# A change to a kernel

A Trainium2 kernel in raw Bass. Each change is traced through the code before it is run; then its result is given, and at the end why.

## The inputs

From the reference program:

~~~python
D_MODEL = 1024
BATCH = 1
SEQ = 256
DEPTH = 1
CHUNK = 64
Q_BLOCK = 128
EPS = 1e-6
D_ATTN = D_MODEL // 2
HEAD_DIM = 64
N_HEADS = D_ATTN // HEAD_DIM
N_IDX_HEADS = 4
IDX_DIM = 64
TOPK_MAX = 256
D_POOL = D_MODEL // 2
POOL_WINDOWS = (2, 4, 8, 16)
N_POOL_GROUPS = len(POOL_WINDOWS)
POOL_GROUP_DIM = D_POOL // N_POOL_GROUPS
N_BRANCH = 2
N_EXPERTS = 32
TOP_K_EXPERTS = 4
D_EXPERT = D_MODEL
SWIGLU_LIMIT = 7.0
SWIGLU_ALPHA = 1.702
_WIDTHS = (D_ATTN, D_ATTN, D_ATTN, N_IDX_HEADS * IDX_DIM, IDX_DIM, N_IDX_HEADS, D_POOL, N_BRANCH * D_MODEL)
D_IN_PROJ = sum(_WIDTHS)
SPLIT_OFFSETS = tuple(int(v) for v in np.cumsum(_WIDTHS)[:-1])
kernel_name = "hybrid_dsa_pool_moe_block"
_drawn_inputs = setup_inputs
def setup_inputs(seed: int = 0) -> dict:
    key = jax.random.key(seed)
    ks = jax.random.split(key, 20)
    f32 = jnp.float32
    nrm = lambda k, shape, s: jax.random.normal(k, shape, f32) * s
    return {
        "x": nrm(ks[0], (BATCH, SEQ, D_MODEL), 1.0),
        "attn_norm_g": 1.0 + nrm(ks[1], (DEPTH, D_MODEL), 0.05),
        "w_in": nrm(ks[2], (DEPTH, D_MODEL, D_IN_PROJ), D_MODEL ** -0.5),
        "q_norm_g": 1.0 + nrm(ks[3], (DEPTH, HEAD_DIM), 0.05),
        "k_norm_g": 1.0 + nrm(ks[4], (DEPTH, HEAD_DIM), 0.05),
        "pool_w": nrm(ks[5], (DEPTH, N_POOL_GROUPS, POOL_GROUP_DIM, POOL_GROUP_DIM), POOL_GROUP_DIM ** -0.5),
        "pool_b": nrm(ks[6], (DEPTH, D_POOL), 0.02),
        "pool_scale": 1.0 + nrm(ks[7], (DEPTH, D_POOL), 0.05),
        "w_branch_attn": nrm(ks[8], (DEPTH, D_ATTN, D_MODEL), D_ATTN ** -0.5),
        "w_branch_pool": nrm(ks[9], (DEPTH, D_POOL, D_MODEL), D_POOL ** -0.5),
        "w_out": nrm(ks[10], (DEPTH, D_MODEL, D_MODEL), D_MODEL ** -0.5),
        "ffn_norm_g": 1.0 + nrm(ks[11], (DEPTH, D_MODEL), 0.05),
        "router_w": nrm(ks[12], (DEPTH, D_MODEL, N_EXPERTS), D_MODEL ** -0.5),
        "router_b": nrm(ks[13], (DEPTH, N_EXPERTS), 0.01),
        "expert_w1": nrm(ks[14], (DEPTH, N_EXPERTS, D_MODEL, 2 * D_EXPERT), D_MODEL ** -0.5),
        "expert_b1": nrm(ks[15], (DEPTH, N_EXPERTS, 2 * D_EXPERT), 0.02),
        "expert_w2": nrm(ks[16], (DEPTH, N_EXPERTS, D_EXPERT, D_MODEL), D_EXPERT ** -0.5),
        "expert_b2": nrm(ks[17], (DEPTH, N_EXPERTS, D_MODEL), 0.02),
    }
def setup_inputs(seed=0):
    import zlib
    import numpy as np
    out = dict(_drawn_inputs(seed))
    spreads = {}
    factors = {'q_norm_g': 4.13, 'k_norm_g': 3.072, 'expert_b1': 5.503, 'expert_b2': 6.362}
    for name, (base, spread) in spreads.items():
        noise = np.random.default_rng([zlib.crc32(name.encode()), seed]).standard_normal(out[name].shape)
        drawn = base * np.exp(spread * noise) if base else spread * noise
        out[name] = __import__('jax').numpy.asarray(drawn.astype(out[name].dtype))
    for name, factor in factors.items():
        out[name] = (out[name] * factor).astype(out[name].dtype)
    return out
~~~

## The kernel

This version passes the check below. Parts that the changes do not touch are left out, as marked.

~~~python
from contextlib import ExitStack
import concourse.bass as bass
# ... lines 3 to 9 stand in the diff
P = 128
BANK = 512
EPS = 1e-6
CHUNK = 64
TOPK_MAX = 256
POOL_WINDOWS = (2, 4, 8, 16)
SWIGLU_LIMIT = 7.0
SWIGLU_ALPHA = 1.702
TOP_EXPERTS = 4
NOT_SELECTED = -1.0e30
INADMISSIBLE = -1.0e38
TAKEN = -3.0e38
SLOTS = 64
FIRST_SLOTS = 64
def block_kernel(nc, x, attn_norm_g, w_in, q_norm_g, k_norm_g, pool_w, pool_b, pool_scale,
                 w_branch_attn, w_branch_pool, w_out, ffn_norm_g, router_w, router_b,
                 expert_w1, expert_b1, expert_w2, expert_b2, out):
    _, T, D = x.shape
    HD = q_norm_g.shape[1]
    DA = w_branch_attn.shape[1]
    H = DA // HD
    G = len(POOL_WINDOWS)
    E = router_w.shape[2]
    FE = expert_w2.shape[2]
    IH, ID = 4, 64
    TT = T // P
    KD = D // P
    KA = DA // P
    TOPK = min(TOPK_MAX, T // 4)
    KEYS = [P * (tt + 1) for tt in range(TT)]
    KEY_AT = [0, KEYS[0]]
    KEYS_ALL = sum(KEYS)
    COL_IQ = 3 * DA
    COL_IK = COL_IQ + IH * ID
    COL_IW = COL_IK + ID
    COL_U = COL_IW + IH
    COL_G = COL_U + DA
    W_IDX = COL_U - COL_IQ
    assert T == 2 * P and D == 1024 and DA == BANK and HD == 64 and FE == D and E == 32
    assert P % CHUNK == 0 and 2 * CHUNK == P and TOPK == CHUNK
    (B_IDX, B_K, B_Q, B_V, B_U, B_G0) = range(6)
    B_WA, B_WP, B_WO = B_G0 + 4, B_G0 + 5, B_G0 + 6
    N_BLOCKS = B_WO + 2
    POSITIONS = 6
    RING = 10
    CHUNK_N = 4096
    W1_ROWS, W2_ROWS = CHUNK_N // (2 * FE), CHUNK_N // D
    W1_CHUNKS, W2_CHUNKS = KD // W1_ROWS, KD // W2_ROWS
    CHUNKS = E * (W1_CHUNKS + W2_CHUNKS)
    SLOT_ORDER = (1, 9, 2, 3, 4, 6, 7, 8, 5, 0)
    with ExitStack() as ctx:
        def sb(name, shape, dt=F32):
            return ctx.enter_context(nc.sbuf_tensor(name, shape, dt))
        def sem(name):
            return ctx.enter_context(nc.semaphore(name))
# ... lines 65 to 86 left out
        xs = sb("xs", [P, TT, D])
        xn = sb("xn", [P, TT, D])
        work = sb("work", [P, 8, BANK])
# ... lines 90 to 92 left out
        uT = xn[:, 0, :].rearrange("p (g t) -> p g t", g=G)
        sumT = xn[:, 1, :].rearrange("p (g t) -> p g t", g=G)
        mergedT = [xn[:, tt, :].rearrange("p (k t) -> p k t", k=KD) for tt in range(TT)]
        x1T = work[:, 1:5].rearrange("p a (b t) -> p a b t", b=4)
# ... lines 97 to 103 stand in the diff
        bias_pick = sb("bias_pick", [P, SLOTS])
        mod_e = sb("mod_e", [P, E])
        b1_rows = sb("b1_rows", [P, BANK])
        ident = sb("ident", [P, P])
# ... lines 108 to 115 stand in the diff
        gain_rows = sb("gain_rows", [8, P])
        vec_rows = sb("vec_rows", [10, P])
        vecs = sb("vecs", [P, 26])
        V_G1, V_PB, V_PS, V_QK, V_G2 = 0, 8, 12, 16, 18
        pool_wsb = sb("pool_wsb", [P, G, P])
        inv_count = sb("inv_count", [P, G, 16])
        top8 = sb("top8", [P, TT, 8])
        stats = sb("stats", [P, 2, 4 * TT])
        head_ss = sb("head_ss", [P, 2 * TT, H])
        eps = sb("eps", [P, 1])
        neg_max = sb("neg_max", [P, TT, H])
        iw = sb("iw", [P, TT, IH])
        max_l = sb("max_l", [P, TT, H])
        den = sb("den", [P, TT, H])
# ... lines 130 to 143 stand in the diff
        bank = [ctx.enter_context(nc.psum_tensor(f"bank{i}", [P, BANK], F32)) for i in range(8)]
        acc = bank[0:4]
        ps_gate, ps_lin, ps_out, ps_gather = bank[4:8]
        x_in = [sem(f"x_in{i}") for i in range(TT)]
        small_in = sem("small_in")
# ... lines 149 to 155 stand in the diff
            gate_ps gate_sb probT_ps probT_sb attn_ps attn_ok attnT_ps attnT_sb diff_ok
            pooled_ps pooled_sb branch_ps merge_ok mergedT_ps mergedT_sb out_ps x1_ok x1_rms
            x1T_ps x1T_act x1T_dve rw_ok logits2_ps rt_top rt_exp rt_ok weight_ok logits2_read weightT_ps weightT_sb first_pick place_ps
            place_ok most_ok result_dve result_act stored bias_ok""".split()
        s = {n: sem(n) for n in names}
# ... lines 161 to 168 stand in the diff
        block = ctx.enter_context(nc.Block())
        class Chain:
            def __init__(self, eng, step):
                self.eng, self.step, self.n = eng, step, 0
            def link(self, ins):
                self.n += 1
                ins.then_inc(self.step, 1)
                self.eng.wait_ge(self.step, self.n)
        def at_block(i):
            return ring[:, i % POSITIONS, :]
        def block_w(i, width, rows=KD):
# ... lines 180 to 190 left out
        PROB_AT = {u: BANK * j + P * i for j, job in enumerate(PROB_JOBS) for i, u in enumerate(job)}
# ... lines 192 to 194 left out
        def w2_chunk(e, c):
            return (e + 1) * (W1_CHUNKS + W2_CHUNKS) + (W1_CHUNKS - W2_CHUNKS if e < E - 1 else -W2_CHUNKS) + c
        W1_LAST = [w1_chunk(e, W1_CHUNKS - 1) for e in range(E)]
        W2_LAST = [w2_chunk(e, W2_CHUNKS - 1) for e in range(E)]
        def chunk_slot(n):
            return ring[:, SLOT_ORDER[n % RING], :]
        def chunk_landed(n):
            return chunk_in[n % RING], 16 * (n // RING + 1)
# ... lines 203 to 205 left out
        def w2_dram(e, c):
            rows = W2_ROWS * P
            return expert_w2[0][bass.ds(e, 1), c * rows:(c + 1) * rows, :].rearrange("a (p k) n -> p (a k n)", p=P)
        def every(ap, step, j):
            at = j // step * step * P
            return ap[:, at:at + step * P].rearrange("p (n k) -> p k n", k=step)[:, j % step, :]
# ... lines 212 to 218 left out
        def gather_first(pe, tt):
            for k in range(KD):
                at = (k % 4) * P + (k // 4) * SLOTS
                mm = pe.matmul(ps_gather[:, at:at + SLOTS], every(xn[:, tt, :], W1_ROWS, k), pick[:, tt, :],
                               start=(tt == 0 and k == 0), stop=(tt == TT - 1), skip_group_check=True)
            return mm
        def transpose_rows(pe):
# ... lines 226 to 234 stand in the diff
                dst = (ps_gate, ps_lin)[q // 2][SLOTS * (q % 2):SLOTS * (q % 2 + 1), :]
                rows = slice(E * q, E * (q + 1))
                mm = pe.matmul(dst, bias_pick[rows, :], b1_rows[rows, :], start=first, stop=not first, skip_group_check=True)
            return mm
        def up(pe, w, c, bias_first=True):
            for a in range(W1_ROWS):
                k = c * W1_ROWS + a
                at = (k % 4) * P + (k // 4) * SLOTS
                for q in range(4):
                    dst = (ps_gate, ps_lin)[q // 2][SLOTS * (q % 2):SLOTS * (q % 2 + 1), :]
                    col = a * 2 * FE + q * BANK
                    mm = pe.matmul(dst, hTe[:, at:at + SLOTS], w[:, col:col + BANK],
                                   start=(k == 0 and not bias_first), stop=(k == KD - 1 and bias_first), skip_group_check=True)
            return mm
# ... lines 249 to 252 left out
        def down(pe, w, c, rows=range(W2_ROWS)):
            for a in rows:
                k = c * W2_ROWS + a
                at = (k % 4) * P + (k // 4) * SLOTS
                for half in range(2):
                    col = a * D + half * BANK
                    mm = pe.matmul(ps_out[SLOTS * half:SLOTS * (half + 1), :], actT_e[:, at:at + SLOTS],
                                   w[:, col:col + BANK], start=(k == 0), stop=(k == KD - 1))
            return mm
        def scatter(pe, done=None):
            for tt in range(TT):
                for half in range(2):
                    rows = halves(half)
                    mm = pe.matmul(acc[2 * tt + half][:, :], putT[rows, tt * P:(tt + 1) * P], out_e[rows, :],
                                   start=False, stop=True, skip_group_check=True)
                    if done is not None:
                        mm.then_inc(done, 1)
            return mm
        def build_pick(ids, e):
            for tt in range(TT):
                last = nc.vector.tensor_scalar(pick[:, tt, :], ids[:, 0:SLOTS], place[:, tt, bass.ds(e, 1)], None, ALU.is_equal)
            return last
        def build_put(ids, e):
            for tt in range(TT):
                last = nc.vector.tensor_scalar(put[:, tt, :], ids[:, :], place[:, tt, bass.ds(e, 1)],
                                               weight[:, tt, bass.ds(e, 1)], ALU.is_equal, ALU.mult)
            return last
        def build_bias_pick(e):
            return nc.vector.tensor_copy(bias_pick[:, :], mod_e[:, bass.ds(e, 1)].to_broadcast([P, SLOTS]))
# ... lines 282 to 288 left out
        def _(sp):
            for tt in range(TT):
                sp.dma_start(xs[:, tt, :], x[0, tt * P:(tt + 1) * P, :]).then_inc(x_in[tt], 16)
# ... lines 292 to 298 stand in the diff
                    dst, src = block_w(i, W_IDX), w_in[0][:, COL_IQ:COL_U]
                elif i < B_WA:
                    col = {B_K: DA, B_Q: 0, B_V: 2 * DA, B_U: COL_U}.get(i, COL_G + (i - B_G0) * BANK)
                    dst, src = block_w(i, BANK), w_in[0][:, col:col + BANK]
                elif i == B_WA:
                    dst, src = block_w(i, D, KA), w_branch_attn[0]
                elif i == B_WP:
                    dst, src = block_w(i, D, KA), w_branch_pool[0]
                else:
                    half = i - B_WO
                    dst, src = block_w(i, D, KD // 2), w_out[0][half * D // 2:(half + 1) * D // 2, :]
# ... lines 310 to 343 left out
            for e in range(1, E):
                if e < E - 1:
                    for c in range(W1_CHUNKS):
                        slot_free(w1_chunk(e + 1, c) - RING)
                        load_w1(e + 1, c)
                for c in range(W2_CHUNKS):
                    slot_free(w2_chunk(e, c) - RING)
# ... lines 351 to 360 stand in the diff
                with sp.Fori(0, PASSES) as r:
                    with sp.Fori(0, E) as e:
                        sp.wait_ge(acc_done, (r * E + e) * (2 * TT) + 2 * TT)
                        for c in range(W1_CHUNKS):
                            sp.dma_start(ring[:, c, :], w1_dram(e, c)).then_inc(f_w, 16)
                        for c in range(W2_CHUNKS):
                            sp.dma_start(ring[:, W1_CHUNKS + c, :], w2_dram(e, c)).then_inc(f_w, 16)
            for j in range(2 * TT):
                tt, cols = j // 2, slice((j % 2) * BANK, (j % 2 + 1) * BANK)
# ... lines 370 to 373 left out
        def _(pool):
            chain = Chain(pool, pool_step)
            chain.link(nc.gpsimd.memset(ident[:, :], 0.0))
            nc.gpsimd.affine_select(out=ident[:, :], in_=ident[:, :], compare_op=ALU.not_equal, fill=1.0,
                                    base=0, pattern=[[-1, P]], channel_multiplier=1).then_inc(s["ident_ok"], 1)
            chain.link(nc.gpsimd.memset(ones[:, :], 1.0))
# ... lines 380 to 387 stand in the diff
            for g, w in enumerate(POOL_WINDOWS):
                nc.gpsimd.tensor_scalar_min(inv_count[:, g, :], inv_count[:, g, :], float(w)).then_inc(s["consts"], 1)
            pool.wait_ge(s["uT_sb"], 2)
            pool.wait_ge(s["inv_ok"], 1)
            src = uT
            for j in range(G):
                dst = (sumT, diffT)[j % 2]
# ... lines 395 to 404 left out
        def _(act):
# ... lines 406 to 493 left out
            for b in range(2):
                act.wait_ge(s["pooled_ps"], b + 1)
                for g in (2 * b, 2 * b + 1):
                    chain.link(nc.scalar.activation(pooledT[:, g, :], bank[b][:, (g % 2) * T:(g % 2 + 1) * T], ACT.Identity,
                                                    bias=vecs[:, V_PB + g:V_PB + g + 1]))
                    nc.scalar.activation(pooledT[:, g, :], pooledT[:, g, :], ACT.Copy,
                                         scale=vecs[:, V_PS + g:V_PS + g + 1]).then_inc(s["pooled_sb"], 1)
            sigmoid(3, 1)
            for j in range(2 * TT):
                act.wait_ge(s["mergedT_ps"], j + 1)
                tt, half = j // 2, j % 2
# ... lines 505 to 534 stand in the diff
            def rows_out(e):
                act.wait_ge(gathered, e)
                nc.scalar.copy(rows_e, ps_gather[:, :]).then_inc(rows_ok, 1)
            def actT_out(e):
                act.wait_ge(actT_ps, e + 1)
# ... lines 540 to 546 stand in the diff
            sigmoid_gate(0)
            putT_out(0)
            rows_out(1)
# ... lines 550 to 576 left out
        def _(dve):
            chain = Chain(dve, dve_step)
# ... lines 579 to 581 left out
            for tt in range(TT):
                dve.wait_ge(s["x_rms"], tt + 1)
                chain.link(nc.vector.reciprocal(stats[:, 0, TT + tt:TT + tt + 1], stats[:, 0, TT + tt:TT + tt + 1]))
                nc.vector.tensor_scalar(xn[:, tt, :], xs[:, tt, :], stats[:, 0, TT + tt:TT + tt + 1], None, ALU.mult).then_inc(s["x_norm"], 1)
            dve.wait_ge(s["vec_ok"], 2)
            for tt in range(TT):
                dve.wait_ge(s["xT_ps"], 2 * tt + 1)
# ... lines 589 to 595 stand in the diff
                nc.vector.tensor_reduce(head_ss[:, n, :], heads(squares), AX_X, ALU.add).then_inc(s["kq_ss"], 1)
                dve.wait_ge(s["kq_rms"], n + 1)
                chain.link(nc.vector.reciprocal(head_ss[:, n, :], head_ss[:, n, :]))
                inv = head_ss[:, n, :].rearrange("p (h a) -> p h a", a=1).to_broadcast([P, H, HD])
                nc.vector.tensor_tensor(heads(dst), heads(src), inv, ALU.mult).then_inc(s["kq_norm"], 1)
# ... lines 601 to 652 left out
            for j in range(2 * TT):
                tt, half = j // 2, j % 2
                cols = slice(half * BANK, (half + 1) * BANK)
                g_p = gates[:, tt, D + half * BANK:D + (half + 1) * BANK]
                dve.wait_ge(s["branch_ps"], j + 1)
                nc.vector.tensor_tensor(merged[:, tt, cols], bank[2 + 2 * (j % 2)][:, :], gates[:, tt, cols], ALU.mult).then_inc(dve_step, 1)
# ... lines 659 to 715 stand in the diff
            def glu(e):
                dve.wait_ge(gemm1, e + 1)
                nc.vector.tensor_scalar(gate_e, ps_gate[:, :], SWIGLU_LIMIT, None, ALU.min).then_inc(gate_ok, 1)
                nc.vector.tensor_scalar(lin_e, ps_lin[:, :], SWIGLU_LIMIT, -SWIGLU_LIMIT, ALU.min, ALU.max).then_inc(lin_ok, 1)
                dve.wait_ge(gate_ok, e + 1)
                dve.wait_ge(lin_ok, e + 1)
                nc.vector.scalar_tensor_tensor(out=lin_e, in0=lin_e, scalar=1.0, in1=gate_e, op0=ALU.add,
                                               op1=ALU.mult).then_inc(half_ok, 1)
                dve.wait_ge(half_ok, e + 1)
                dve.wait_ge(sig_ok, e + 1)
# ... lines 726 to 731 stand in the diff
                glu(e)
                if e < E - 1:
                    build_bias_pick(e + 1).then_inc(s["bias_ok"], 1)
                    rows_in(e + 1)
                    if e < E - 2:
                        build_pick(slot_id, e + 2).then_inc(pick_ok, 1)
                    dve.wait_ge(put_ps, e + 1)
                    build_put(slot_id, e + 1).then_inc(put_ok, 1)
            most_reg = dve.value_load(most_i[0:1, 0:1], min_val=0, max_val=T)
            with dve.If(most_reg > FIRST_SLOTS):
                with dve.Fori(0, PASSES) as r:
                    dve.wait_ge(acc_done, r * (2 * TT * E) + 2 * TT)
                    nc.vector.tensor_scalar(slot_fb[:, :], slot_fb[:, :], float(SLOTS), None, ALU.add).then_inc(f_ids, 1)
                    with dve.Fori(0, E) as e:
                        n = r * E + e
                        dve.wait_ge(f_ids, r + 2)
                        dve.wait_ge(acc_done, n * (2 * TT) + 2 * TT)
                        build_bias_pick(e)
                        build_pick(slot_fb, e)
                        build_put(slot_fb, e).then_inc(f_pick, 1)
                        dve.wait_ge(f_rowsT, n + 1)
                        rowsT_out().then_inc(f_hT, 1)
                        dve.wait_ge(f_g1, n + 1)
                        nc.vector.tensor_scalar(gate_e, ps_gate[:, :], SWIGLU_LIMIT, None, ALU.min).then_inc(f_gate, 1)
                        nc.vector.tensor_scalar(lin_e, ps_lin[:, :], SWIGLU_LIMIT, -SWIGLU_LIMIT, ALU.min, ALU.max).then_inc(f_lin, 1)
# ... lines 757 to 768 left out
        def _(pe):
# ... lines 770 to 920 left out
            def transpose_merged(tt):
                for half in range(2):
                    pe.wait_ge(s["merge_ok"], 2 * tt + half + 1)
                    if tt:
                        pe.wait_ge(s["mergedT_sb"], half + 1)
                    else:
                        pe.wait_ge(s["attnT_sb"], TT)
# ... lines 928 to 966 stand in the diff
            branches(3)
# ... lines 968 to 1001 stand in the diff
                    pe.wait_ge(actT_sb, e)
                    up_bias(pe)
                pe.wait_ge(hTe_ok, e + 1)
# ... lines 1005 to 1016 stand in the diff
                pe.wait_ge(put_sb, e + 1)
# ... lines 1018 to 1031 stand in the diff
                for tt in range(TT):
                    mm = gather(pe, tt)
                mm.then_inc(gathered, 1)
            def transpose_act_expert(e):
                pe.wait_ge(glu_ok, e + 1)
                transpose_act(pe).then_inc(actT_ps, 1)
            def transpose_rows_expert(e):
                pe.wait_ge(rows_ok, e)
# ... lines 1040 to 1073 stand in the diff
            most_reg = pe.value_load(most_i[0:1, 0:1], min_val=0, max_val=T)
            with pe.If(most_reg > FIRST_SLOTS):
                with pe.Fori(0, PASSES * E) as n:
                    pe.wait_ge(f_pick, n + 1)
# ... lines 1078 to 1118 left out
~~~

## The check

Each version is built for the chip and then run in the instruction-level simulator with its race detector on. The run must end, and the outputs must be finite and agree with the reference within bounds. A version can fail by a data race, a semaphore race, a deadlock, NaN or inf, wrong values, a read of memory that it has not written, or a refusal by the build. The simulator fills memory that was never written with NaN and refuses most reads of bytes that still belong to an earlier tile.

## Change 1, to the kernel above

~~~diff
--- before.py
+++ after.py
@@ -3,7 +3,6 @@
 from concourse import mybir
 F32 = mybir.dt.float32
 I32 = mybir.dt.int32
-U32 = mybir.dt.uint32
 ALU = mybir.AluOpType
 ACT = mybir.ActivationFunctionType
 AX_X = mybir.AxisListType.X
@@ -97,7 +96,6 @@
         hTe, act_e, gate_e, sig_e, lin_e, actT_e = (work[:, i] for i in range(6))
         out_e, rows_e = work[:, 6], work[:, 7]
         g2_rows = work[0:KD // W1_ROWS, 7, 0:W1_ROWS * P]
-        b2_all = work[0:E, 5:7, :].rearrange("p a n -> p (a n)")
         pick = sb("pick", [P, TT, SLOTS])
         put = sb("put", [P, TT, 2 * SLOTS])
         putT = sb("putT", [P, TT * P])
@@ -108,8 +106,8 @@
         ones = sb("ones", [P, P])
         before = sb("before", [P, P])
         slot_id = sb("slot_id", [P, 2 * SLOTS])
-        expert_id = sb("expert_id", [P, TOP_EXPERTS * E])
-        slot_fb = expert_id
+        slot_fb = sb("slot_fb", [P, 2 * SLOTS])
+        b2_rows = sb("b2_rows", [P, D // 4])
         rw = sb("rw", [P, KD, E])
         rb = sb("rb", [P, E])
         unselected = work[:, 3, 0:KEYS_ALL]
@@ -130,14 +128,11 @@
         qk_gain = sb("qk_gain", [P, 1])
         logit = sb("logit", [P, TT, E])
         rt8 = sb("rt8", [P, TT, 8])
-        ri8 = sb("ri8", [P, TT, 8], U32)
-        rid = sb("rid", [P, TT, 8])
-        rexp = sb("rexp", [P, TT, 8])
+        rexp = sb("rexp", [P, TT, E])
         rsum = sb("rsum", [P, TT, 4])
-        onehot = sb("onehot", [P, 2, TOP_EXPERTS * E])
         chosen = sb("chosen", [P, TT, E])
-        weight = sb("weight", [P, TT, E])
-        weightT = pool_wsb[0:E, 0:2, :].rearrange("p g d -> p (g d)")
+        weight = sb("weight", [P, TT, 4 * E])
+        weightT = pool_wsb[:, 0:2, :].rearrange("p g d -> p (g d)")
         place = sb("place", [P, TT, E])
         most = sb("most", [1, 8])
         most_i = sb("most_i", [1, 8], I32)
@@ -149,7 +144,8 @@
         block_in = [sem(f"block_in{i}") for i in range(N_BLOCKS)]
         b2_in = sem("b2_in")
         chunk_in = [sem(f"chunk_in{i}") for i in range(RING)]
-        tail_in = sem("tail_in")
+        TAIL = ((0, 2), (2, 3), (3, 4))
+        tail_in = [sem(f"tail_in{i}") for i in range(len(TAIL))]
         chunk_used = sem("chunk_used")
         names = """gain_in consts inv_ok ident_ok vec_row_ok vec_ps vec_ok x_rms x_norm xT_ps hT_dve hT_act
             idx_ps iw_ps idx_sb iw_sb k_ps q_ps kq_sq kq_ss kq_rms kq_norm dots_ps relu_ok mask_ok v_ps v_sb kT_ps kT_sb qT_ps qT_sb logit_ps masked negmax prob_ok uT_ps uT_sb
@@ -161,8 +157,8 @@
         dve_step, act_step, pool_step = sem("dve_step"), sem("act_step"), sem("pool_step")
         pick_ok, gathered, hTe_ok, gemm1, gate_ok, sig_ok, half_ok, glu_ok = (
             sem(n) for n in "pick_ok gathered hTe_ok gemm1 gate_ok sig_ok half_ok glu_ok".split())
-        put_ok, put_ps, put_sb, actT_ps, actT_sb, gemm2, out_ok, lin_ok, rows_ok, rowsT_ps = (
-            sem(n) for n in "put_ok put_ps put_sb actT_ps actT_sb gemm2 out_ok lin_ok rows_ok rowsT_ps".split())
+        put_ok, put_ps, put_sb, actT_ps, actT_sb, gemm2, out_ok, lin_ok, rows_ok, rowsT_ps, scattered = (
+            sem(n) for n in "put_ok put_ps put_sb actT_ps actT_sb gemm2 out_ok lin_ok rows_ok rowsT_ps scattered".split())
         acc_done = sem("acc_done")
         f_w, f_pick, f_ps, f_hT, f_g1, f_gate, f_sig, f_lin, f_half, f_glu, f_actT, f_actTs, f_g2, f_out, f_ids, f_rows, f_rowsT = (
             sem("f_" + n) for n in "w pick ps hT g1 gate sig lin half glu actT actTs g2 out ids rows rowsT".split())
@@ -226,9 +222,9 @@
             for j in range(4):
                 mm = pe.transpose(ps_gather[:, j * P:(j + 1) * P], every(rows_e, W1_ROWS, j), ident[:, :])
             return mm
-        def transpose_put(pe):
-            for tt in range(TT):
-                mm = pe.transpose(ps_out[:, tt * P:(tt + 1) * P], put[:, tt, :], ident[:, :])
+        def transpose_put(pe, dst=ps_out):
+            for tt in range(TT):
+                mm = pe.transpose(dst[:, tt * P:(tt + 1) * P], put[:, tt, :], ident[:, :])
             return mm
         def up_bias(pe, first=True):
             for q in range(4):
@@ -292,7 +288,7 @@
             def used(i):
                 done, n = {B_IDX: (s["idx_ps"], 2), B_K: (s["k_ps"], TT), B_Q: (s["q_ps"], TT), B_V: (s["v_ps"], TT),
                            B_U: (s["uT_ps"], 2), B_WA: (s["branch_ps"], 2 * TT), B_WP: (s["branch_ps"], 2 * TT),
-                           B_WO: (s["out_ps"], 2 * TT)}.get(i, (s["gate_ps"], TT * (i - B_G0 + 1)))
+                           B_WO: (s["out_ps"], 2 * TT + 1)}.get(i, (s["gate_ps"], TT * (i - B_G0 + 1)))
                 sp.wait_ge(done, n)
             def load_block(i):
                 if i == B_IDX:
@@ -351,10 +347,9 @@
                     if (e, c) != (E - 1, W2_CHUNKS - 1):
                         load_w2(e, c)
                         continue
-                    n, half = w2_chunk(e, c), CHUNK_N // 2
-                    src = w2_dram(e, c)
-                    sp.dma_start(chunk_slot(n)[:, 0:half], src[:, 0:half]).then_inc(chunk_in[n % RING], 16)
-                    sp.dma_start(chunk_slot(n)[:, half:CHUNK_N], src[:, half:CHUNK_N]).then_inc(tail_in, 16)
+                    n, src = w2_chunk(e, c), w2_dram(e, c)
+                    for i, (a, b) in enumerate(TAIL):
+                        sp.dma_start(chunk_slot(n)[:, a * D:b * D], src[:, a * D:b * D]).then_inc(tail_in[i], 16)
             sp.wait_ge(s["most_ok"], 1)
             most_reg = sp.value_load(most_i[0:1, 0:1], min_val=0, max_val=T)
             with sp.If(most_reg > FIRST_SLOTS):
@@ -380,8 +375,6 @@
             nc.gpsimd.affine_select(out=before[:, :], in_=ones[:, :], compare_op=ALU.is_gt, fill=0.0,
                                     base=0, pattern=[[1, P]], channel_multiplier=-1).then_inc(s["consts"], 1)
             nc.gpsimd.iota(slot_id[:, :], [[0, 2], [1, SLOTS]], base=1, channel_multiplier=0,
-                           allow_small_or_imprecise_dtypes=True).then_inc(s["consts"], 1)
-            nc.gpsimd.iota(expert_id[:, :], [[0, TOP_EXPERTS], [1, E]], base=0, channel_multiplier=0,
                            allow_small_or_imprecise_dtypes=True).then_inc(s["consts"], 1)
             chain.link(nc.gpsimd.iota(inv_count[:, :, :], [[0, G], [1, 16]], base=1, channel_multiplier=0,
                                       allow_small_or_imprecise_dtypes=True))
@@ -505,30 +498,35 @@
                 nc.scalar.copy(mergedT[tt][:, 4 * half:4 * half + 4, :],
                                bank[6 + half][:, :].rearrange("p (k t) -> p k t", k=4)).then_inc(s["mergedT_sb"], 1)
             act.wait_ge(s["attn_ps"], TT)
-            act.dma_start(b2_all, expert_b2[0]).then_inc(b2_in, 16)
-            for tt in range(TT):
-                part = stats[:, 1, 2 * tt:2 * tt + 1]
-                rms = stats[:, 1, 2 * tt + 1:2 * tt + 2]
-                act.wait_ge(s["x1_ok"], 2 * tt + 1)
-                chain.link(nc.scalar.activation(hTe, xs[:, tt, 0:BANK], ACT.Square, accum_out=part))
-                chain.link(nc.scalar.activation(part, part, ACT.Identity, bias=eps[:, 0:1], scale=1.0 / D))
-                for b in range(2 - tt):
-                    act.wait_ge(s["x1T_ps"], 2 * tt + b + 1)
-                    nc.scalar.copy(x1T[:, 2 * tt + b, :, :], bank[4 + 2 * tt + b][:, :].rearrange("p (k t) -> p k t", k=4)).then_inc(s["x1T_act"], 1)
-                act.wait_ge(s["x1_ok"], 2 * tt + 2)
-                chain.link(nc.scalar.activation(hTe, xs[:, tt, BANK:D], ACT.Square, accum_out=rms))
-                nc.scalar.activation(rms, rms, ACT.Sqrt, bias=part, scale=1.0 / D).then_inc(s["x1_rms"], 1)
-                if tt:
-                    act.wait_ge(s["weightT_ps"], 1)
-                    nc.scalar.copy(weightT[:, 0:P], ps_lin[0:E, 0:P]).then_inc(s["weightT_sb"], 1)
+            for q in range(4):
+                act.dma_start(b2_rows[E * q:E * (q + 1), :], expert_b2[0][:, q * D // 4:(q + 1) * D // 4]).then_inc(b2_in, 16)
+            def square_sum(tt, at, n, dst):
+                chain.link(nc.scalar.activation(hTe[:, 0:n], xs[:, tt, at:at + n], ACT.Square, accum_out=dst))
+            part0, rms0, part1, more1, rms1 = (stats[:, 1, i:i + 1] for i in (0, 1, 2, 4, 3))
+            act.wait_ge(s["x1_ok"], 1)
+            square_sum(0, 0, BANK, part0)
+            chain.link(nc.scalar.activation(part0, part0, ACT.Identity, bias=eps[:, 0:1], scale=1.0 / D))
+            act.wait_ge(s["x1_ok"], 2)
+            square_sum(0, BANK, BANK, rms0)
+            nc.scalar.activation(rms0, rms0, ACT.Sqrt, bias=part0, scale=1.0 / D).then_inc(s["x1_rms"], 1)
+            for b in range(2):
+                act.wait_ge(s["x1T_ps"], b + 1)
+                nc.scalar.copy(x1T[:, b, :, :], bank[4 + b][:, :].rearrange("p (k t) -> p k t", k=4)).then_inc(s["x1T_act"], 1)
+            act.wait_ge(s["x1_ok"], 3)
+            square_sum(1, 0, BANK, part1)
+            chain.link(nc.scalar.activation(part1, part1, ACT.Identity, bias=eps[:, 0:1], scale=1.0 / D))
+            act.wait_ge(s["x1_ok"], 4)
+            square_sum(1, BANK, BANK // 2, more1)
+            chain.link(nc.scalar.activation(more1, more1, ACT.Identity, bias=part1, scale=1.0 / D))
+            act.wait_ge(s["x1T_ps"], 3)
+            nc.scalar.copy(x1T[:, 2, :, :], bank[4][:, :].rearrange("p (k t) -> p k t", k=4)).then_inc(s["x1T_act"], 1)
+            act.wait_ge(s["x1_ok"], 5)
+            square_sum(1, 3 * BANK // 2, BANK // 2, rms1)
+            nc.scalar.activation(rms1, rms1, ACT.Sqrt, bias=more1, scale=1.0 / D).then_inc(s["x1_rms"], 1)
+            for tt in range(TT):
                 act.wait_ge(s["rt_top"], tt + 1)
-                nc.scalar.activation(rexp[:, tt, 0:TOP_EXPERTS], rt8[:, tt, 0:TOP_EXPERTS], ACT.Exp,
-                                     bias=rsum[:, tt, 0:1], accum_out=rsum[:, tt, 1:2]).then_inc(s["rt_exp"], 1)
-                if tt == 0:
-                    nc.scalar.activation(stats[:, 0, 0:1], eps[:, 0:1], ACT.Sqrt).then_inc(act_step, 1)
-                    chain.n += 1
-            act.wait_ge(s["weightT_ps"], 2)
-            nc.scalar.copy(weightT[:, P:T], acc[3][0:E, P:T]).then_inc(s["weightT_sb"], 1)
+                nc.scalar.activation(rexp[:, tt, :], logit[:, tt, :], ACT.Exp, bias=rsum[:, tt, 0:1]).then_inc(s["rt_exp"], 1)
+            chain.link(nc.scalar.activation(stats[:, 0, 0:1], eps[:, 0:1], ACT.Sigmoid))
             def sigmoid_gate(e):
                 act.wait_ge(gate_ok, e + 1)
                 nc.scalar.activation(sig_e, gate_e, ACT.Sigmoid, scale=SWIGLU_ALPHA).then_inc(sig_ok, 1)
@@ -540,7 +538,11 @@
                 nc.scalar.copy(actT_e, ps_gate[:, :]).then_inc(actT_sb, 1)
             def putT_out(e):
                 act.wait_ge(put_ps, e + 1)
-                nc.scalar.copy(putT[:, :], ps_out[:, 0:T]).then_inc(put_sb, 1)
+                if e == 0:
+                    nc.scalar.copy(weightT, ps_out[:, T:2 * T]).then_inc(s["weightT_sb"], 1)
+                if e == E - 1:
+                    act.wait_ge(scattered, 1)
+                nc.scalar.copy(putT[:, :], (ps_gather if e == E - 1 else ps_out)[:, 0:T]).then_inc(put_sb, 1)
             def out_out(e):
                 act.wait_ge(gemm2, e + 1)
                 nc.scalar.copy(out_e, ps_out[:, :]).then_inc(out_ok, 1)
@@ -589,7 +591,10 @@
                 gain = vecs[:, V_G1:V_G1 + 4].rearrange("p (k a) -> p k a", a=1).to_broadcast([P, 4, P])
                 nc.vector.tensor_tensor(hT[:, 0:4, tt * P:(tt + 1) * P], bank[2 * tt][:, :].rearrange("p (k t) -> p k t", k=4),
                                         gain, ALU.mult).then_inc(s["hT_dve"], 1)
-            dve.wait_ge(s["consts"], 3 + G)
+            dve.wait_ge(s["ident_ok"], 1)
+            chain.link(nc.vector.tensor_reduce(mod_e[:, :], ident[:, :].rearrange("p (q e) -> p e q", q=4), AX_X, ALU.add))
+            build_bias_pick(0).then_inc(s["bias_ok"], 1)
+            dve.wait_ge(s["consts"], 2 + G)
             nc.vector.reciprocal(inv_count[:, :, :], inv_count[:, :, :]).then_inc(s["inv_ok"], 1)
             def norm_heads(n, src, dst):
                 dve.wait_ge(s["kq_sq"], n + 1)
@@ -659,57 +664,54 @@
                 chain.n += 1
                 chain.link(nc.vector.tensor_tensor(g_p, bank[3 + 2 * (j % 2)][:, :], g_p, ALU.mult))
                 nc.vector.tensor_tensor(merged[:, tt, cols], merged[:, tt, cols], g_p, ALU.add).then_inc(s["merge_ok"], 1)
-            def add_out(j):
-                tt, half = j // 2, j % 2
-                cols = slice(half * BANK, (half + 1) * BANK)
-                dve.wait_ge(s["out_ps"], j + 1)
-                nc.vector.tensor_tensor(xs[:, tt, cols], xs[:, tt, cols], bank[j][:, :], ALU.add).then_inc(s["x1_ok"], 1)
-            hot = onehot[:, 0, :].rearrange("p (k e) -> p k e", k=TOP_EXPERTS)
-            weighted = onehot[:, 1, :].rearrange("p (k e) -> p k e", k=TOP_EXPERTS)
+            def add_out(n, tt, cols, ps):
+                dve.wait_ge(s["out_ps"], n)
+                nc.vector.tensor_tensor(xs[:, tt, cols], xs[:, tt, cols], ps, ALU.add).then_inc(s["x1_ok"], 1)
             def choose(tt):
                 rstd = stats[:, 1, 2 * tt + 1:2 * tt + 2]
                 dve.wait_ge(s["x1_rms"], tt + 1)
                 chain.link(nc.vector.reciprocal(rstd, rstd))
                 dve.wait_ge(s["logits2_ps"], tt + 1)
-                nc.vector.scalar_tensor_tensor(out=logit[:, tt, :], in0=bank[7 - tt][:, 0:E],
+                nc.vector.scalar_tensor_tensor(out=logit[:, tt, :], in0=bank[(7, 4)[tt]][:, 0:E],
                                                scalar=rstd, in1=rb[:, :], op0=ALU.mult, op1=ALU.add).then_inc(s["logits2_read"], 1)
                 dve.wait_ge(s["logits2_read"], tt + 1)
                 chain.link(nc.vector.max(rt8[:, tt, :], logit[:, tt, :]))
-                chain.link(nc.vector.max_index(out=ri8[:, tt, :], in_max=rt8[:, tt, :], in_values=logit[:, tt, :]))
-                chain.link(nc.vector.tensor_copy(rid[:, tt, :], ri8[:, tt, :]))
-                ids = rid[:, tt, 0:TOP_EXPERTS].rearrange("p (k a) -> p k a", a=1).to_broadcast([P, TOP_EXPERTS, E])
-                chain.link(nc.vector.tensor_tensor(hot, expert_id[:, :].rearrange("p (k e) -> p k e", k=TOP_EXPERTS), ids, ALU.is_equal))
-                nc.vector.tensor_reduce(chosen[:, tt, :], onehot[:, 0, :].rearrange("p (k e) -> p e k", k=TOP_EXPERTS), AX_X, ALU.add).then_inc(s["rt_ok"], 1)
+                chain.link(nc.vector.memset(rt8[:, tt, TOP_EXPERTS:8], TAKEN))
+                chain.link(nc.vector.match_replace(out=chosen[:, tt, :], in_to_replace=rt8[:, tt, :],
+                                                   in_values=logit[:, tt, :], imm_value=TAKEN))
+                nc.vector.tensor_scalar(chosen[:, tt, :], chosen[:, tt, :], TAKEN / 2, None, ALU.is_lt).then_inc(s["rt_ok"], 1)
                 nc.vector.tensor_scalar(rsum[:, tt, 0:1], rt8[:, tt, 0:1], -1.0, None, ALU.mult).then_inc(s["rt_top"], 1)
                 nc.vector.tensor_scalar(xn[:, tt, :], xs[:, tt, :], rstd, None, ALU.mult)
             def weigh(tt):
                 dve.wait_ge(s["rt_exp"], tt + 1)
+                chain.link(nc.vector.tensor_tensor(rexp[:, tt, :], rexp[:, tt, :], chosen[:, tt, :], ALU.mult))
+                chain.link(nc.vector.tensor_reduce(rsum[:, tt, 1:2], rexp[:, tt, :], AX_X, ALU.add))
                 chain.link(nc.vector.reciprocal(rsum[:, tt, 2:3], rsum[:, tt, 1:2]))
-                share = rexp[:, tt, 0:TOP_EXPERTS].rearrange("p (k a) -> p k a", a=1).to_broadcast([P, TOP_EXPERTS, E])
-                chain.link(nc.vector.scalar_tensor_tensor(out=weighted, in0=hot, scalar=rsum[:, tt, 2:3], in1=share, op0=ALU.mult, op1=ALU.mult))
-                nc.vector.tensor_reduce(weight[:, tt, :], onehot[:, 1, :].rearrange("p (k e) -> p e k", k=TOP_EXPERTS), AX_X, ALU.add).then_inc(s["weight_ok"], 1)
+                share = rexp[:, tt, :].rearrange("p (a e) -> p a e", a=1).to_broadcast([P, 4, E])
+                nc.vector.tensor_scalar(weight[:, tt, :].rearrange("p (a e) -> p a e", a=4), share, rsum[:, tt, 2:3], None,
+                                        ALU.mult).then_inc(s["weight_ok"], 1)
             def locate(tt):
                 dve.wait_ge(s["place_ps"], tt + 1)
-                nc.vector.scalar_tensor_tensor(out=place[:, tt, :], in0=ps_gate[:, tt * E:(tt + 1) * E], scalar=1.0,
+                nc.vector.scalar_tensor_tensor(out=place[:, tt, :], in0=ps_out[:, tt * E:(tt + 1) * E], scalar=1.0,
                                                in1=chosen[:, tt, :], op0=ALU.add, op1=ALU.mult).then_inc(s["place_ok"], 1)
                 dve.wait_ge(s["place_ok"], tt + 1)
                 nc.vector.tensor_scalar(pick[:, tt, :], slot_id[:, 0:SLOTS], place[:, tt, 0:1], None, ALU.is_equal).then_inc(s["first_pick"], 1)
-            for j in range(3):
-                add_out(j)
+            add_out(1, 0, slice(0, BANK), bank[0][:, :])
+            add_out(2, 0, slice(BANK, D), bank[1][:, :])
+            add_out(3, 1, slice(0, BANK), bank[2][:, :])
+            add_out(4, 1, slice(BANK, BANK + BANK // 2), bank[3][:, 0:BANK // 2])
             choose(0)
-            weigh(0)
-            add_out(3)
-            dve.wait_ge(s["x1T_ps"], 2 * TT)
-            nc.vector.tensor_copy(x1T[:, 3, :, :], bank[7][:, :].rearrange("p (k t) -> p k t", k=4)).then_inc(s["x1T_dve"], 1)
             locate(0)
+            dve.wait_ge(s["x1T_ps"], 4)
+            nc.vector.tensor_copy(x1T[:, 3, 0:2, :], bank[5][:, 0:BANK // 2].rearrange("p (k t) -> p k t", k=2)).then_inc(s["x1T_dve"], 1)
+            add_out(5, 1, slice(BANK + BANK // 2, D), bank[0][:, 0:BANK // 2])
+            dve.wait_ge(s["x1T_ps"], 5)
+            nc.vector.tensor_copy(x1T[:, 3, 2:4, :], bank[1][:, 0:BANK // 2].rearrange("p (k t) -> p k t", k=2)).then_inc(s["x1T_dve"], 1)
             choose(1)
             locate(1)
-            chain.link(nc.vector.tensor_reduce(most[0:1, 0:1], ps_gate[0:1, 2 * E:3 * E], AX_X, ALU.max))
+            chain.link(nc.vector.tensor_reduce(most[0:1, 0:1], ps_out[0:1, 2 * E:3 * E], AX_X, ALU.max))
             nc.vector.tensor_copy(most_i[0:1, 0:1], most[0:1, 0:1]).then_inc(s["most_ok"], 1)
-            chain.link(nc.vector.tensor_reduce(mod_e[:, :], ident[:, :].rearrange("p (q e) -> p e q", q=4), AX_X, ALU.add))
-            build_bias_pick(0).then_inc(s["bias_ok"], 1)
-            weigh(1)
-            nc.vector.tensor_scalar(slot_fb[:, :], slot_id[:, :], float(FIRST_SLOTS - SLOTS), None, ALU.add).then_inc(f_ids, 1)
+            weigh(0)
             def rows_in(e):
                 dve.wait_ge(rowsT_ps, e + 1)
                 rowsT_out().then_inc(hTe_ok, 1)
@@ -726,6 +728,8 @@
                 nc.vector.tensor_tensor(act_e, lin_e, sig_e, ALU.mult).then_inc(glu_ok, 1)
             rows_in(0)
             build_pick(slot_id, 1).then_inc(pick_ok, 1)
+            weigh(1)
+            nc.vector.tensor_scalar(slot_fb[:, :], slot_id[:, :], float(FIRST_SLOTS - SLOTS), None, ALU.add).then_inc(f_ids, 1)
             dve.wait_ge(s["weight_ok"], TT)
             build_put(slot_id, 0).then_inc(put_ok, 1)
             for e in range(E):
@@ -928,39 +932,45 @@
                     for j in range(4):
                         mm = pe.transpose(bank[6 + half][:, j * P:(j + 1) * P], merged[:, tt, (4 * half + j) * P:(4 * half + j + 1) * P], ident[:, :])
                     mm.then_inc(s["mergedT_ps"], 1)
-            def project_out(tt, half, blocks=range(KD)):
+            def project_out(tt, cols, ps, blocks=range(KD)):
                 pe.wait_ge(s["mergedT_sb"], 2 * tt + 2)
                 for k in blocks:
                     w = block_w(B_WO + k // 4, D, KD // 2)
-                    mm = pe.matmul(bank[2 * tt + half][:, :], mergedT[tt][:, k, :],
-                                   w[:, k % 4, half * BANK:(half + 1) * BANK], start=(k == 0), stop=(k == KD - 1))
+                    mm = pe.matmul(ps, mergedT[tt][:, k, :], w[:, k % 4, cols], start=(k == 0), stop=(k == KD - 1))
                 if k == KD - 1:
                     mm.then_inc(s["out_ps"], 1)
-            def transpose_x1(tt, b):
-                pe.wait_ge(s["x1_ok"], 2 * tt + b + 1)
-                for j in range(4):
-                    mm = pe.transpose(bank[4 + 2 * tt + b][:, j * P:(j + 1) * P], every(xs[:, tt, :], W1_ROWS, 4 * b + j), ident[:, :])
+            def transpose_x1(tt, blocks, ps):
+                for j, k in enumerate(blocks):
+                    mm = pe.transpose(ps[:, j * P:(j + 1) * P], every(xs[:, tt, :], W1_ROWS, k), ident[:, :])
                 mm.then_inc(s["x1T_ps"], 1)
-            def route(tt):
-                for k in range(KD):
-                    if k == 0:
-                        pe.wait_ge(s["x1T_act"], 2 + tt)
-                    if tt and k == KD // 2:
-                        pe.wait_ge(s["x1T_dve"], 1)
-                    mm = pe.matmul(bank[7 - tt][:, 0:E], x1T[:, 2 * tt + k // 4, k % 4, :], rw[:, k, :], start=(k == 0), stop=(k == KD - 1))
-                mm.then_inc(s["logits2_ps"], 1)
+            def route(tt, blocks):
+                for k in blocks:
+                    mm = pe.matmul(bank[(7, 4)[tt]][:, 0:E], x1T[:, 2 * tt + k // 4, k % 4, :], rw[:, k, :], start=(k == 0), stop=(k == KD - 1))
+                if k == KD - 1:
+                    mm.then_inc(s["logits2_ps"], 1)
             def place_tokens(tt):
                 pe.wait_ge(s["rt_ok"], tt + 1)
                 for at, w in (((0, before), (E, ones), (2 * E, ones)), ((E, before), (2 * E, ones)))[tt]:
-                    mm = pe.matmul(ps_gate[:, at:at + E], w[:, :], chosen[:, tt, :], start=(tt == 0 and at == 0),
+                    mm = pe.matmul(ps_out[:, at:at + E], w[:, :], chosen[:, tt, :], start=(tt == 0 and at == 0),
                                    stop=True, skip_group_check=True)
                 mm.then_inc(s["place_ps"], 1)
-            def transpose_weight(tt):
-                pe.wait_ge(s["weight_ok"], tt + 1)
-                pe.transpose((acc[3] if tt else ps_lin)[0:E, tt * P:(tt + 1) * P], weight[:, tt, :], ident[:, :]).then_inc(s["weightT_ps"], 1)
-            def start_acc(j):
-                return pe.matmul(acc[j][:, :], weightT[:, (j // 2) * P:(j // 2 + 1) * P], b2_all[:, (j % 2) * BANK:(j % 2 + 1) * BANK],
-                                 start=True, stop=True, skip_group_check=True)
+            def transpose_weight():
+                pe.wait_ge(s["weight_ok"], TT)
+                for tt in range(TT):
+                    pe.transpose(ps_out[:, T + tt * P:T + (tt + 1) * P], weight[:, tt, :], ident[:, :])
+            X1_FIRST = (1, 2)
+            def add_x1(j):
+                return pe.matmul(acc[j][:, :], ident[:, :], xs[:, j // 2, (j % 2) * BANK:(j % 2 + 1) * BANK],
+                                 start=j in X1_FIRST, stop=True, skip_group_check=True)
+            def start_acc():
+                pe.wait_ge(s["weightT_sb"], 1)
+                pe.wait_ge(b2_in, 16 * 4)
+                for order in ((0, 2, 1, 3), (1, 3, 0, 2)):
+                    for i, q in enumerate(order):
+                        j, rows = 2 * (i // 2) + q // 2, slice(E * q, E * (q + 1))
+                        first = j not in X1_FIRST and order[i] == ((0, 2, 1, 3)[i])
+                        pe.matmul(acc[j][:, (q % 2) * T:(q % 2 + 1) * T], weightT[rows, (i // 2) * P:(i // 2 + 1) * P],
+                                  b2_rows[rows, :], start=first, stop=True, skip_group_check=True)
             for j in range(3):
                 branches(j)
             transpose_merged(0)
@@ -968,34 +978,47 @@
             for i in (B_WO, B_WO + 1):
                 pe.wait_ge(block_in[i], 16)
             pe.wait_ge(s["pooled_sb"], G)
-            project_out(0, 0)
+            lo, hi = slice(0, BANK), slice(BANK, D)
+            hi_a, hi_b = slice(BANK, BANK + BANK // 2), slice(BANK + BANK // 2, D)
+            project_out(0, lo, bank[0][:, :])
             transpose_merged(1)
-            project_out(0, 1)
+            project_out(0, hi, bank[1][:, :])
             pe.wait_ge(s["merge_ok"], 2 * TT)
-            project_out(1, 0)
-            transpose_x1(0, 0)
-            transpose_x1(0, 1)
+            project_out(1, lo, bank[2][:, :])
+            pe.wait_ge(s["x1_ok"], 2)
+            transpose_x1(0, range(0, 4), bank[4])
+            transpose_x1(0, range(4, 8), bank[5])
+            project_out(1, hi_a, bank[3][:, 0:BANK // 2])
             pe.wait_ge(s["rw_ok"], 1)
-            project_out(1, 1, range(0, 2))
-            route(0)
-            project_out(1, 1, range(2, 6))
-            pe.wait_ge(s["consts"], 3 + G)
+            pe.wait_ge(s["x1T_act"], 2)
+            route(0, range(KD))
+            pe.wait_ge(s["x1_ok"], 3)
+            transpose_x1(1, range(0, 4), bank[4])
+            project_out(1, hi_b, bank[0][:, 0:BANK // 2], range(0, 5))
+            pe.wait_ge(s["consts"], 2 + G)
             place_tokens(0)
-            transpose_weight(0)
-            project_out(1, 1, range(6, KD))
-            transpose_x1(1, 0)
-            pe.wait_ge(s["logits2_read"], 1)
-            transpose_x1(1, 1)
-            route(1)
-            pe.wait_ge(s["weightT_sb"], 1)
+            pe.wait_ge(s["x1_ok"], 4)
+            transpose_x1(1, range(4, 6), bank[5])
+            project_out(1, hi_b, bank[0][:, 0:BANK // 2], range(5, 7))
             pe.wait_ge(s["first_pick"], 1)
             gather_first(pe, 0)
+            project_out(1, hi_b, bank[0][:, 0:BANK // 2], range(7, 8))
+            pe.wait_ge(s["x1T_act"], 3)
+            route(1, range(0, 4))
+            pe.wait_ge(s["x1T_dve"], 1)
+            route(1, range(4, 6))
+            pe.wait_ge(s["x1_ok"], 5)
+            transpose_x1(1, range(6, 8), bank[1])
+            add_x1(2)
+            pe.wait_ge(s["x1T_dve"], 2)
+            route(1, range(6, 8))
+            pe.wait_ge(s["logits2_read"], 2)
+            pe.wait_ge(s["bias_ok"], 1)
+            up_bias(pe)
             place_tokens(1)
             pe.wait_ge(s["first_pick"], 2)
             gather_first(pe, 1).then_inc(rowsT_ps, 1)
-            def add_x1(j):
-                return pe.matmul(acc[j][:, :], ident[:, :], xs[:, j // 2, (j % 2) * BANK:(j % 2 + 1) * BANK],
-                                 start=False, stop=True, skip_group_check=True)
+            add_x1(1)
             def up_expert(e):
                 if e:
                     pe.wait_ge(s["bias_ok"], e + 1)
@@ -1005,12 +1028,9 @@
                 for c in range(W1_CHUNKS):
                     n = w1_chunk(e, c)
                     pe.wait_ge(*chunk_landed(n))
-                    mm = up(pe, chunk_slot(n), c, bias_first=e > 0)
+                    mm = up(pe, chunk_slot(n), c)
                     if c < W1_CHUNKS - 1:
                         mm.then_inc(chunk_used, 1)
-                if e == 0:
-                    pe.wait_ge(s["bias_ok"], 1)
-                    mm = up_bias(pe, first=False)
                 mm.then_inc(gemm1, 1)
             def down_expert(e):
                 pe.wait_ge(actT_sb, e + 1)
@@ -1018,14 +1038,21 @@
                 for c in range(W2_CHUNKS):
                     n = w2_chunk(e, c)
                     pe.wait_ge(*chunk_landed(n))
-                    if n < CHUNKS - 1:
-                        mm = down(pe, chunk_slot(n), c)
-                    else:
-                        down(pe, chunk_slot(n), c, range(0, W2_ROWS // 2))
-                        pe.wait_ge(tail_in, 16)
-                        mm = down(pe, chunk_slot(n), c, range(W2_ROWS // 2, W2_ROWS))
+                    mm = down(pe, chunk_slot(n), c)
                     if c < W2_CHUNKS - 1:
                         mm.then_inc(chunk_used, 1)
+                mm.then_inc(gemm2, 1)
+            def down_last():
+                pe.wait_ge(actT_sb, E)
+                pe.wait_ge(out_ok, E - 1)
+                n = w2_chunk(E - 1, 0)
+                pe.wait_ge(*chunk_landed(n))
+                down(pe, chunk_slot(n), 0)
+                scatter(pe).then_inc(scattered, 1)
+                n = w2_chunk(E - 1, 1)
+                for i, (a, b) in enumerate(TAIL):
+                    pe.wait_ge(tail_in[i], 16)
+                    mm = down(pe, chunk_slot(n), 1, range(a, b))
                 mm.then_inc(gemm2, 1)
             def gather_expert(e):
                 pe.wait_ge(pick_ok, e)
@@ -1040,34 +1067,34 @@
                 transpose_rows(pe).then_inc(rowsT_ps, 1)
             def transpose_put_expert(e):
                 pe.wait_ge(put_ok, e + 1)
-                if e:
+                if e and e < E - 1:
                     pe.wait_ge(out_ok, e)
-                transpose_put(pe).then_inc(put_ps, 1)
+                transpose_put(pe, ps_gather if e == E - 1 else ps_out).then_inc(put_ps, 1)
             up_expert(0)
-            transpose_weight(1)
+            transpose_weight()
             transpose_put_expert(0)
             gather_expert(1)
-            pe.wait_ge(s["weightT_sb"], 2)
-            pe.wait_ge(b2_in, 16)
-            for j in range(2 * TT):
-                start_acc(j)
             transpose_act_expert(0)
             transpose_rows_expert(1)
             for e in range(E - 1):
                 up_expert(e + 1)
+                if e == 0:
+                    start_acc()
                 if e + 2 < E:
                     gather_expert(e + 2)
                 down_expert(e)
                 transpose_act_expert(e + 1)
                 if e + 2 < E:
                     transpose_rows_expert(e + 2)
-                pe.wait_ge(out_ok, e + 1)
-                scatter(pe)
+                    pe.wait_ge(out_ok, e + 1)
+                    scatter(pe)
                 transpose_put_expert(e + 1)
                 if e == E // 2:
                     for j in range(2 * TT):
-                        add_x1(j)
-            down_expert(E - 1)
+                        if j not in X1_FIRST:
+                            add_x1(j)
+            down_last()
+            pe.wait_ge(put_sb, E)
             pe.wait_ge(out_ok, E)
             scatter(pe, acc_done)
             pe.wait_ge(s["most_ok"], 1)
~~~

### Trace

1. Hunks in order.
- Header: `U32`, `b2_all`, `expert_id`, `ri8`, `rid` and `onehot` go. `slot_fb` and `b2_rows` are new. `rexp` grows to `[P,TT,32]` and `weight` to `[P,TT,128]`. `weightT` takes all 128 partitions of `pool_wsb`.
- Semaphores: `tail_in` becomes three, `scattered` is new.
- `transpose_put` takes a destination. `used(B_WO)` becomes `out_ps` 5. The last W2 chunk loads in three DMAs.
- Pool: one iota goes, so `consts` ends at 2+G.
- ACT: four b2 DMAs, new square sums, exp over all 32 logits, `weightT` copied in `putT_out(0)`, and a `scattered` wait at expert 31.
- DVE: `mod_e` and `bias_pick` built early, five `add_out`s, `match_replace` selection, placement from `ps_out`.
- PE: `project_out(1, hi)` split over banks 3 and 0, new transposes and routing, early `up_bias`, `start_acc` by row tiles, `down_last`.

2. Space. Changes per partition: `slot_fb` +512 against `expert_id` -512, `b2_rows` +1024, `ri8` and `rid` -128, `rexp` +192, `onehot` -1024, `weight` +768. Net +832 bytes. Visible tensors with a ring of 10·16384 come to about 212,464 bytes of roughly 212,992. Lines 65 to 86 and 90 to 92 are hidden, so the total cannot be formed; this stays a small risk.

3. `consts`. Pool increments once for `before`, once for `slot_id`, and G times in the min loop: 2+G. Both printed waits say `2 + G`. The DVE reciprocal of `inv_count` still follows every min.

4. Output projection.
- `out_ps` runs 1 (bank 0), 2 (bank 1), 3 (bank 2), 4 (bank 3, 256 columns), 5 (bank 0 again).
- Does the second use of bank 0 collide with `add_out(1)`? PE has passed `wait_ge(s["x1_ok"], 3)`, so that read is over.
- `add_out(5)` writes columns 768:1024 of `xs[:,1]`. With W1_ROWS = 2, `every` blocks 0-3 need columns 0:512 (x1_ok 3), blocks 4,5 need 512:768 (x1_ok 4), blocks 6,7 need 768:1024 (x1_ok 5). Each PE wait matches.

5. x1 transposes.
- `x1T_ps` 1 and 2 fill banks 4 and 5, freed by `x1T_act` 2. Count 3 refills bank 4, freed by `x1T_act` 3 before `route(1)` starts there. Count 4 refills bank 5 and DVE copies it (`x1T_dve` 1). Count 5 goes to bank 1, whose `add_out(2)` reader is covered by x1_ok 5.
- `add_x1(1)` overwrites bank 1 only after `x1T_dve` 2. `add_x1(2)` overwrites bank 2 after x1_ok 3.

6. Can PE and DVE block each other? DVE goes `choose(0)`, `locate(0)`, x1T_ps 4, `out_ps` 5. PE needs rt_ok 1, then issues `place_tokens(0)`, x1T_ps 4, and needs first_pick 1, which `locate(0)` gives before asking for `out_ps` 5. ACT produces x1_rms 1 before x1T_act and x1_rms 2 after x1_ok 5; `choose(1)` wants that later. `weigh(0)` wants rt_exp 1, which ACT issues after rt_top 1. No cycle.

7. `stats` indices unpack as part0=0, rms0=1, part1=2, more1=4, rms1=3, inside width 8. The variance is accumulated through linked instructions, and `choose` reads indices 1 and 3. `hTe` scratch is finished at x1_rms 2, before `rows_in(0)` writes it.

8. `xn` reuse. `choose(0)` overwrites `mergedT[0]` after x1_rms 1, hence after out_ps 2. `choose(1)` overwrites `mergedT[1]` after out_ps 5. That write carries no increment, yet `first_pick` comes from a later DVE instruction; DVE is a strict FIFO queue and semaphore updates fire at completion. `gather_first` is behind it.

9. Selection. `max` gives eight values, entries 4:8 become -3e38, `match_replace` marks the four matches, and `is_lt` -1.5e38 makes a 0/1 mask. The first three are linked. Exponentials of all logits are masked, summed and normalised: the same shares. `share` broadcasts `[P,1,32]` to `[P,4,32]`, fitting `weight`.

10. Placement in bank 6. ACT's last read of it precedes mergedT_sb 4, which PE has awaited. Only the first matmul has `start`; the columns E and 2E then overwrite cleared bits and accumulate at tt=1. The most-count read is linked before `weigh(1)`, and `transpose_weight` waits weight_ok 2 before touching the bank.

11. Early `up_bias`. `bias_pick` is ordered by `bias_ok` 1. Bank 4's logits are read (logits2_read 2) and bank 5 is freed by x1T_dve 1. Nothing writes banks 4 or 5 until `up_expert(0)`, where `bias_first=True` gives `start=False`: accumulation on the bias. Who orders `b1_rows`? Its load is hidden; no printed wait for it was removed, and DVE steps through `choose(1)` still precede. It cannot be closed further.

12. `weightT`. ACT copies `ps_out[:, 256:512]` after put_ps 1, issued behind both transposes. `down_expert(0)` waits put_sb 1, so bank 6 is free. `start_acc` waits weightT_sb and all 64 of `b2_in`.

13. `start_acc` coverage. First order: (tt0,q0), (tt0,q2), (tt1,q1), (tt1,q3), reaching acc 0,1,2,3. Second: (tt0,q1), (tt0,q3), (tt1,q0), (tt1,q2). All eight quarters appear once. `start` is set on acc 0 and 3 in the first order only; acc 1 and 2 add onto x1. Do different row tiles hit one bank together? The fifth matmul (row tile 1, bank 0) follows the third on its own tile. The TensorE page of the Trainium skill says matmuls start and end in program order, so the first is over. The sixth does the same for bank 1 and, being behind the fourth, shields the last two.

14. x1 sums. `add_x1` for 1 and 2 runs early, for 0 and 3 at e=16. Each runs once.

15. Tail. Slots 190 and 191; TAIL ranges cover columns 0:2048, 2048:3072, 3072:4096, each with its own semaphore. `down` with rows 0-1, 2, 3 completes k=4..7. The missing `chunk_used` increment belongs to chunk 190, past the last freed index 181.

16. Last scatter. At e=30 no scatter runs in the loop; `transpose_put_expert(31)` writes bank 7, freed by hTe_ok 32. `down_last` waits actT_sb 32 and out_ok 31, scatters expert 30 with `putT` from put_sb 31, then increments `scattered`. ACT's `putT_out(31)` waits on that. If ACT issued it before `actT_out(31)`, PE and ACT would wait for ever. The loop order is in lines 550 to 576, left out, so the printed text shows neither case. `out_out(31)` follows gemm2 32, behind the scatter, and the final scatter has put_sb 32 and out_ok 32.

17. Weighing. No printed line shows a race, wrong start flag or count mismatch. The riskiest new access is the overwrite of `putT` for expert 31, closed by `act.wait_ge(scattered, 1)`; its hidden issue order leaves a deadlock risk, with space a lesser one. The forecast is a pass.

Verdict before the run: it passes the check (chance of passing: 69 in 100).

### Result

The version failed with a data race.

~~~text
PsumBankConflict: PSUM bank conflict (core 0): PE WRITE(bank0) and the earlier PE WRITE(bank0) both use PSUM bank 0, partitions 0-31, and nothing orders them: the earlier instruction is PE instruction #522 and engine PE is only synchronized with PE instructions through #485. PSUM collision: two Tensor Engine matmuls from different row tiles (stationary operands at SBUF partitions 0 and 32, tiling mode 32x128) write the same PSUM bank quadrant (partitions 0-127 and 0-127) without ordering. The PE array runs different row tiles of one tiling mode concurrently; on trn2 this is NRT error 1004 (PSUM_COLLISION) at 4 or more fp32 columns per matmul and silently wrong sums at 1-2 columns.
Prior Instruction I-2664 :  PE Matmult wait:S[b2_in]>=64 out=[dt.float32@bank0_set:[[512, 128], [1, 256]]] in=[dt.float32@b2_rows_set:[[256, 32], [1, 256]], dt.float32@pool_wsb_set:[[512, 32], [1, 128]]] start_tensor_calc=True stop_tensor_calc=True tile_size=(32, 128) tile_position=(0, 0) 
Current Instruction I-2668 :  PE Matmult out=[dt.float32@bank0_set+256:[[512, 128], [1, 256]]] in=[dt.float32@b2_rows_set+8192:[[256, 32], [1, 256]], dt.float32@pool_wsb_set+16384:[[512, 32], [1, 128]]] start_tensor_calc=False stop_tensor_calc=True tile_size=(32, 128) tile_position=(32, 0) 
~~~

## Trying a fix

The message names two writes to bank 0, I-2664 at row tile 0 and I-2668 at row tile 32. In `start_acc` these are the first and fifth matmuls: `order` begins with quarter 0 in the first pass and quarter 1 in the second, and both give `j` = 0. The offsets 8192 and 16384 are 32 rows of 256 and of 512. Step 13 relied on queue order, but row tiles of one mode run concurrently, so the fourth matmul shields nothing. Banks 1, 2 and 3 repeat the slip. The change set it off by spreading `b2_rows` over four row groups. A completion wait must stand between the passes. Counting the first pass's last matmul covers its predecessors, since matmuls complete in order. Widening `b2_rows` to avoid the clash would cost scarce space.

~~~diff
--- before.py
+++ after.py
@@ -153,5 +153,5 @@
             pooled_ps pooled_sb branch_ps merge_ok mergedT_ps mergedT_sb out_ps x1_ok x1_rms
             x1T_ps x1T_act x1T_dve rw_ok logits2_ps rt_top rt_exp rt_ok weight_ok logits2_read weightT_ps weightT_sb first_pick place_ps
-            place_ok most_ok result_dve result_act stored bias_ok""".split()
+            place_ok most_ok result_dve result_act stored bias_ok b2_ps""".split()
         s = {n: sem(n) for n in names}
         dve_step, act_step, pool_step = sem("dve_step"), sem("act_step"), sem("pool_step")
@@ -970,6 +970,9 @@
                         j, rows = 2 * (i // 2) + q // 2, slice(E * q, E * (q + 1))
                         first = j not in X1_FIRST and order[i] == ((0, 2, 1, 3)[i])
-                        pe.matmul(acc[j][:, (q % 2) * T:(q % 2 + 1) * T], weightT[rows, (i // 2) * P:(i // 2 + 1) * P],
-                                  b2_rows[rows, :], start=first, stop=True, skip_group_check=True)
+                        mm = pe.matmul(acc[j][:, (q % 2) * T:(q % 2 + 1) * T], weightT[rows, (i // 2) * P:(i // 2 + 1) * P],
+                                       b2_rows[rows, :], start=first, stop=True, skip_group_check=True)
+                    if order[0] == 0:
+                        mm.then_inc(s["b2_ps"], 1)
+                        pe.wait_ge(s["b2_ps"], 1)
             for j in range(3):
                 branches(j)
~~~

Each pass touches every bank of `acc` once, so one wait between them separates all four pairs of row tiles. `b2_ps` is raised once and awaited after its own increment, which cannot deadlock; it adds one semaphore and no tile space. `scatter` keeps one row tile per bank. The remaining risk is a fault hidden later, chiefly the left-out ACT order around `putT_out(31)` and `scattered`. A pass is expected. Chance of passing: 83 in 100.

The patched version passed the check.

The run confirms that one completion wait between the two orders of `start_acc` satisfies the check. The patched version was not run on a chip. The patch cures the fault and keeps `b2_rows` as the change laid it out. It gives up any overlap between the two passes, also for matmuls on different banks. That `scatter` keeps one row tile per bank follows from its printed lines: bank and rows both go by `half`.

## Why change 1 failed

The PSUM page of the Trainium skill decides the case: different row tiles may not access one bank at the same time, and software must order them. Disjoint columns do not help. Before the change, each bank received one matmul from `b2_all`, on one row group.

On a chip this is a documented hazard: 256 columns exceeds the four at which error 1004 was measured. Whether three intervening matmuls would keep these two apart is not run.

The trace in hindsight. Step 13 found the pair and closed it wrongly with "so the first is over". That the fifth matmul follows the third on its own tile is true, but the step reasons as if a matmul started only after its predecessor had completed. The TensorE page of the Trainium skill says that starts and ends each come in program order, but also that one matmul's drain overlaps the next one's fill. In-order ends therefore do not show that the first write is over when the fifth begins. The patched version's wait does show it, since it holds back the second pass until the fourth matmul has ended.

Step 13's closings for the other banks fall with it, and so does step 17's "No printed line shows a race". Step 17 also names the overwrite of `putT` as the riskiest new access; the access that failed is in `start_acc`.

Step 15 calls 190 and 191 slots; they are chunk numbers, held in ring slots 1 and 9. The space risk in step 2 and the deadlock risk in step 16 did not come about: the patched version passed.

To carry over. When a matmul with a short contraction is split over row groups, list the row tile and PSUM bank of each instruction. Any bank written by two row tiles of one tiling mode whose outputs share a 32-partition quadrant needs explicit ordering; queue order and disjoint columns do not supply it.
